# A change to a kernel

A Trainium2 kernel in Tile for eight cores. Each change is traced through the code before it is run; then its result is given, and at the end why.

## The inputs

From the reference program:

~~~python
D_MODEL = 1024
BATCH = 1
SEQ = 512
DEPTH = 2
HEAD_DIM = 64
HEADS_PER_GROUP = 4
GROUP_WIDTH = HEADS_PER_GROUP * HEAD_DIM
N_MIXERS = 4
D_MIX = N_MIXERS * GROUP_WIDTH
MLA_Q_RANK = 192
MLA_KV_RANK = 128
MLA_NOPE_DIM = HEAD_DIM
MLA_ROPE_DIM = 32
MLA_V_DIM = HEAD_DIM
ROPE_THETA = 10000.0
Q_BLOCK = 128
MOBA_BLOCK = 256
MOBA_TOPK = 3
MOBA_Q_CHUNK = 32
CONV_WIDTH = 31
NUM_BUCKETS = 32
MAX_DISTANCE = 1024
NORM_EPS = 1e-6
COLS_MLA = MLA_Q_RANK + MLA_KV_RANK + MLA_ROPE_DIM
COLS_SB = 3 * GROUP_WIDTH
COLS_MOBA = 3 * GROUP_WIDTH
COLS_CONV = 2 * GROUP_WIDTH
COLS_GATE = D_MIX
D_IN_PROJ = COLS_MLA + COLS_SB + COLS_MOBA + COLS_CONV + COLS_GATE
SPLITS = [COLS_MLA, COLS_MLA + COLS_SB, COLS_MLA + COLS_SB + COLS_MOBA,
          COLS_MLA + COLS_SB + COLS_MOBA + COLS_CONV]
kernel_name = "hymba_mla_stickbreak_moba_conformer"
_drawn_inputs = setup_float32
def setup_float32(seed: int = 0) -> dict:
    key = jax.random.key(0)
    ks = jax.random.split(key, 16)
    f32 = jnp.float32
    def nrm(k, shape, fan_in):
        return jax.random.normal(k, shape, f32) * (fan_in ** -0.5)
    def gain(k, shape):
        return 1.0 + 0.05 * jax.random.normal(k, shape, f32)
    return {
        "x": jax.random.normal(ks[0], (BATCH, SEQ, D_MODEL), f32),
        "pre_norm_g": gain(ks[1], (DEPTH, D_MODEL)),
        "w_in": nrm(ks[2], (DEPTH, D_MODEL, D_IN_PROJ), D_MODEL),
        "mla_q_norm_g": gain(ks[3], (DEPTH, MLA_Q_RANK)),
        "mla_w_uq": nrm(ks[4], (DEPTH, MLA_Q_RANK, HEADS_PER_GROUP * (MLA_NOPE_DIM + MLA_ROPE_DIM)), MLA_Q_RANK),
        "mla_kv_norm_g": gain(ks[5], (DEPTH, MLA_KV_RANK)),
        "mla_w_ukv": nrm(ks[6], (DEPTH, MLA_KV_RANK, HEADS_PER_GROUP * (MLA_NOPE_DIM + MLA_V_DIM)), MLA_KV_RANK),
        "rel_bias": 0.2 * jax.random.normal(ks[7], (NUM_BUCKETS, HEADS_PER_GROUP), f32),
        "conv_dw_w": nrm(ks[8], (DEPTH, CONV_WIDTH, GROUP_WIDTH), CONV_WIDTH),
        "conv_dw_b": 0.02 * jax.random.normal(ks[9], (DEPTH, GROUP_WIDTH), f32),
        "conv_ln_g": gain(ks[10], (DEPTH, GROUP_WIDTH)),
        "conv_ln_b": 0.02 * jax.random.normal(ks[11], (DEPTH, GROUP_WIDTH), f32),
        "conv_pw_w": nrm(ks[12], (DEPTH, GROUP_WIDTH, GROUP_WIDTH), GROUP_WIDTH),
        "conv_pw_b": 0.02 * jax.random.normal(ks[13], (DEPTH, GROUP_WIDTH), f32),
        "w_out": nrm(ks[14], (DEPTH, D_MIX, D_MODEL), D_MIX),
        "post_norm_g": gain(ks[15], (DEPTH, D_MODEL)),
    }
def setup_float32(seed=0):
    import zlib
    import numpy as np
    out = dict(_drawn_inputs(seed))
    spreads = {}
    factors = {'mla_q_norm_g': 6.989,
     'mla_kv_norm_g': 3.938,
     'conv_ln_b': 3.807,
     'conv_dw_b': 2.779,
     'conv_pw_b': 3.793}
    for name, (base, spread) in spreads.items():
        noise = np.random.default_rng([zlib.crc32(name.encode()), seed]).standard_normal(out[name].shape)
        drawn = base * np.exp(spread * noise) if base else spread * noise
        out[name] = __import__('jax').numpy.asarray(drawn.astype(out[name].dtype))
    for name, factor in factors.items():
        out[name] = (out[name] * factor).astype(out[name].dtype)
    return out
def setup_inputs():
    return {k: jnp.asarray(v).astype(jnp.bfloat16) for k, v in setup_float32(0).items()}
~~~

## The kernel

This version passes the check below.

~~~python
import contextlib
import math
import types
import numpy as np
import concourse.bass as bass
from concourse import mybir
BF = mybir.dt.bfloat16
F32 = mybir.dt.float32
F32R = mybir.dt.float32r
ACT = mybir.ActivationFunctionType
OP = mybir.AluOpType
AX = mybir.AxisListType
GROUPS = [list(range(8))]
EPS = 1e-6
NEG = -30000.0
ORDERS = ((
    "hq cast K kT Q CV qT SM kmr cem ce zcm KN VM km UQ xg nmb zc XS G vml x4 r12 qm TAP Pb qmr gem MS sp "
    "cvs ge CT V csrc nma tc Db Pa bst CUM vsm crs Da MT cn AT PTbA PTbD ST sg aT PVO cv2 PTaA oas2 "
    "PVS csem GC oas1 cse PTaD to gecm PVM gec sT obs PW tm OP1 sgc yc OP2 ym OP3 "
), (
    "hq CV Q cem ce K qT xg XS kmr kT VM x4 UQ SM vml qm r12 KN nmb TAP km G cvs qmr Pb zcm CT Db zc "
    "MS csrc gem tc V nma bst Pa sp vsm crs ge cn MT Da ST CUM PTbD cv2 PTbA AT csem aT sg PVO PTaD "
    "PTaA oas2 PVS cse oas1 PVM obs to sT tm PW OP1 yc ym OP2 OP3 "
))
BUCKET_STARTS = [1, 2, 3, 4, 5, 6, 7, 8, 9, 10, 11, 12, 13, 14, 15, 16,
                 21, 27, 35, 46, 59, 77, 99, 128, 166, 216, 280, 363, 470]
def input_shard_spec():
    return {"x": (None, ("core_a", "core_b", "hbm"), None)}
def bf16_array(a):
    import ml_dtypes
    return np.asarray(a, np.float32).astype(ml_dtypes.bfloat16)
def constants():
    p = np.arange(128)
    ident = np.eye(128)
    anti = np.eye(128)[::-1]
    neg_tri = -(p[:, None] >= p[None, :]).astype(np.float32)
    neg_one = -np.ones((128, 128))
    pair = ((p[:, None] % 64) == (p[None, :] % 64)).astype(np.float32) / 1024.0
    per_half = []
    for hf in range(2):
        row = 64 * (p // 32) + p % 32 + 32 * hf
        sb = np.concatenate(
            [np.where(128 * kb + p[:, None] < row[None, :], 0.0, NEG) for kb in range(2)], 1)
        k = np.arange(256)
        ml = np.where(k[None, :] <= row[:, None], 0.0, NEG)
        per_half.append(np.concatenate([anti, neg_tri, neg_one, sb, ml], 1))
    cb = bf16_array(np.stack(per_half))
    freqs = (10000.0 ** (-np.arange(16, dtype=np.float32) / 16)).astype(np.float32)
    ang = np.arange(512, dtype=np.float32)[:, None] * freqs[None, :]
    cos, sin = np.cos(ang).astype(np.float32), np.sin(ang).astype(np.float32)
    cf = np.zeros((8, 128, 320), np.float32)
    scale = 96 ** -0.5
    for r in range(8):
        hf = r % 2
        c, s = cos[64 * r:64 * r + 64], sin[64 * r:64 * r + 64]
        cf[r, 64:96, 0:64] = np.concatenate([c, c], 1).T
        cf[r, 96:128, 0:64] = np.concatenate([-s, s], 1).T
        q = np.arange(256)
        row = 64 * (q // 32) + q % 32 + 32 * hf
        cf[r, 64:96, 64:320] = np.concatenate([cos[row], cos[row]], 1).T * scale
        cf[r, 96:128, 64:320] = np.concatenate([-sin[row], sin[row]], 1).T * scale
    d = 511 - np.arange(1024)
    bucket = np.searchsorted(np.array(BUCKET_STARTS), np.maximum(d, 0), side="right")
    onehot = np.zeros((33, 1024), np.float32)
    for i in range(1024):
        onehot[bucket[i] if d[i] >= 0 else 32, i] = 1.0
    sel = np.zeros((128, 4, 9))
    for r in range(4):
        for g in range(8):
            if 4 * g + r <= 30:
                sel[30 - 4 * g - r, r, g] = 1.0
        sel[31, r, 8] = 1.0
    eye4 = (p[:, None] % 32 == np.arange(32)[None, :]).astype(np.float32)
    return cb, cf, bf16_array(onehot), bf16_array(
        np.concatenate([ident, pair, sel.reshape(128, 36), eye4], 1))
def kernel(tc, ins, outs):
    nc = tc.nc
    cb_np, cf_np, oh_np, ip_np = constants()
    cb_dram = nc.inline_tensor(cb_np, "const_bf")
    cf_dram = nc.inline_tensor(cf_np, "const_f32")
    ip_dram = nc.inline_tensor(ip_np, "const_ident")
    oh_dram = nc.inline_tensor(oh_np, "const_onehot")
    bvec = nc.dram_tensor("bias_vec", [4096], BF)
    spid = nc.sync.partition_id()
    sh, shf = spid // 2, spid % 2
    tpid = nc.tensor.partition_id()
    thf = tpid % 2
    ppid = nc.gpsimd.partition_id()
    phf = ppid % 2
    w_in, w_out = ins["w_in"], ins["w_out"]
    with tc.sbuf_pool(name="sb", bufs=1) as sb, \
            tc.psum_pool(name="ps", bufs=1) as pp, contextlib.ExitStack() as stack:
        def st(name, shape, dt=BF):
            return sb.tile(shape, dt, name=name)
        def tmp(name, shape, dt=BF):
            return sb.tile(shape, dt, name=name, tag=name)
        def bank(b, dt=F32):
            return pp.tile([128, 512 if dt == F32 else 1024], dt, name=f"bank{b}", tag=f"b{b}")
        def order(inst, after, sync=True):
            cls = mybir.DependencyClass.Sync if sync else mybir.DependencyClass.NoSync
            tc.add_manual_dep(inst.ins, after.ins.name,
                              mybir.DependencyInfo(cls, mybir.DependencyReason.DATA), reason="order")
        def load(out, in_, after=None, eng=None):
            d = (eng or nc.sync).dma_start(out=out, in_=in_)
            if after is not None:
                order(d, after)
            return d
        class InOrder:
            def __init__(self, eng):
                self.eng, self.last = eng, None
            def follow(self, inst):
                if self.last is not None:
                    order(inst, self.last, sync=False)
                self.last = inst
                return inst
            def __getattr__(self, name):
                call = getattr(self.eng, name)
                return lambda *a, **k: self.follow(call(*a, **k))
        pe, pool, vec, act = (InOrder(e) for e in (nc.tensor, nc.gpsimd, nc.vector, nc.scalar))
        xb = st("xb", [128, 512])
        for half in (1, 0):
            load(out=xb[64 * half:64 * half + 64, :], in_=ins["x"][0][:, 512 * half:512 * half + 512],
                 eng=nc.scalar if half else nc.sync)
        ip = st("ip", [128, 324])
        nc.sync.dma_start(out=ip[:], in_=ip_dram[:, :])
        ident, pair_b = ip[:, 0:128], ip[:, 128:256]
        cb_src = cb_dram[bass.ds(shf, 1)].rearrange("o p n -> (o p) n")
        cb = st("cb", [128, 896])
        anti = cb[:, 0:128]
        neg_tri, neg_one = cb[:, 128:256], cb[:, 256:384]
        sb_mask = cb[:, 384:640].rearrange("p (k q) -> p k q", k=2)
        ml_mask = cb[:, 640:896]
        cf = st("cf", [128, 320], F32)
        junkw = st("junkw", [128, 512])
        x4 = st("x4", [128, 544])
        epst = st("epst", [128, 1], F32)
        pool.memset(junkw[:], 0.0)
        pair = st("pair", [128, 128], F32)
        vec.tensor_copy(pair[:], pair_b)
        def warm(n):
            w = bank(7)
            for _ in range(n):
                pe.matmul(w[:], junkw[:, 0:128], junkw[:], start=True, stop=True)
        warm(5)
        gpre = st("gpre", [128, 2, 512])
        gpost = st("gpost", [128, 2, 512])
        def load_gain(t, src, l, after=None):
            for half in range(2):
                a = src[l:l + 1, 512 * half:512 * half + 512]
                load(out=t[64 * half:64 * half + 64, l], in_=bass.AP(
                    tensor=a.tensor, offset=a.offset, ap=[[0, 64], [1, 512]]), after=after,
                     eng=nc.sync if after or not half else nc.scalar)
        load_gain(gpre, ins["pre_norm_g"], 0)
        nc.scalar.preload_act_table_set("natural_log_exp_and_others")
        def load_gains(after):
            for half in range(2):
                a = ins["post_norm_g"][:, 512 * half:512 * half + 512]
                load(out=gpost[64 * half:64 * half + 64], in_=bass.AP(
                    tensor=a.tensor, offset=a.offset, ap=[[0, 64], [1024, 2], [1, 512]]), after=after)
            load_gain(gpre, ins["pre_norm_g"], 1, after)
        dwraw = st("dwraw", [32, 2, 32])
        oh = sb.tile([33, 1024], BF, name="oh", tag="yn")
        relb = st("relb", [33, 4])
        vec.memset(relb[32:33, :], NEG)
        wms = [st(f"wm{l}", [128, 8, 384]) for l in range(2)]
        wqkvs = [st(f"wqkv{l}", [128, 8, 3, 2, 64]) for l in range(2)]
        wcs = [st(f"wc{l}", [128, 8, 2, 32]) for l in range(2)]
        wghs = [st(f"wgh{l}", [128, 8, 3, 64]) for l in range(2)]
        wgcs = [st(f"wgc{l}", [128, 8, 256]) for l in range(2)]
        wos = [st(f"wo{l}", [128, 8, 1024]) for l in range(2)]
        def wi(l):
            return w_in[l].rearrange("(c p) n -> p c n", p=128)
        def load_wm(l, after=None):
            wm = wms[l]
            load(out=wm[:, :, 0:352], in_=wi(l)[:, :, 0:352], after=after)
        def swap_wm(l):
            wm = wms[l]
            pool.tensor_copy(wm[:, :, 352:368], wm[:, :, 336:352])
            pool.tensor_copy(wm[:, :, 368:384], wm[:, :, 320:336])
        def load_qkv(l, i, after=None):
            for m in range(2):
                d = load(out=wqkvs[l][:, :, i, m, :],
                         in_=wi(l)[:, :, bass.ds(352 + 768 * m + 256 * i + sh * 64, 64)], after=after)
            return d
        def load_wc(l, after=None):
            for i in range(2):
                d = load(out=wcs[l][:, :, i, :], in_=wi(l)[:, :, bass.ds(1888 + 256 * i + spid * 32, 32)],
                         after=after)
            return d
        def load_wg(l, after=None):
            for m in range(3):
                load(out=wghs[l][:, :, m], in_=wi(l)[:, :, bass.ds(2400 + 256 * m + sh * 64, 64)], after=after)
        def load_wgc(l, after=None):
            load(out=wgcs[l][:], in_=wi(l)[:, :, 3168:3424], after=after)
        def load_wo(l, after, parts=range(4)):
            for n in parts:
                if n < 2:
                    load(out=wos[l][64 * n:64 * n + 64, 0:4, :],
                         in_=w_out[l][256 * n + 256:256 * n + 512].rearrange("(h d) n -> d h n", d=64),
                         after=after)
                else:
                    c, row = ((6, 768), (4, 0))[n - 2]
                    load(out=wos[l][:, c:c + 2, :],
                         in_=w_out[l][row:row + 256].rearrange("(c p) n -> p c n", p=128), after=after)
        load_wm(0)
        load_qkv(0, 1)
        glat = st("glat", [128, 2, 3])
        load(out=glat[:, :, 0], in_=ins["mla_q_norm_g"][:, 0:128].rearrange("o p -> p o"), eng=nc.gpsimd)
        load(out=glat[0:64, :, 1], in_=ins["mla_q_norm_g"][:, 128:192].rearrange("o p -> p o"), eng=nc.gpsimd)
        load(out=glat[:, :, 2], in_=ins["mla_kv_norm_g"][:, :].rearrange("o p -> p o"), eng=nc.gpsimd)
        load(out=cf[:], in_=cf_dram[bass.ds(spid, 1)].rearrange("o p n -> (o p) n"))
        pool.memset(x4[:, 0:32], 0.0)
        pool.memset(epst[:], EPS)
        load(out=dwraw[0:31], in_=ins["conv_dw_w"][:, :, bass.ds(ppid * 32, 32)].rearrange("l t c -> t l c"),
             eng=nc.gpsimd)
        load(out=dwraw[31:32], eng=nc.gpsimd,
             in_=ins["conv_dw_b"][:, bass.ds(ppid * 32, 32)].rearrange("(o l) c -> o l c", o=1))
        load(out=relb[0:32, :], in_=ins["rel_bias"][:, :], eng=nc.gpsimd)
        load(out=oh[:], in_=oh_dram[:, :], eng=nc.gpsimd)
        uqa = st("uqa", [128, 2, 96])
        uqb = st("uqb", [64, 2, 96])
        uq = ins["mla_w_uq"]
        ukv = st("ukv", [128, 2, 128])
        bv = sb.tile([4, 1024], BF, name="bv", tag="ge")
        hank = st("hank", [128, 2, 512])
        lnp = st("lnp", [128, 2, 2, 2])
        lnpf = st("lnpf", [128, 2, 2, 2], F32)
        wpw = st("wpw", [128, 2, 2, 256])
        pwb = st("pwb", [128, 2, 2])
        def bias_table():
            for i in range(2):
                ps = bank(5 + 2 * i)
                pe.matmul(ps[0:4, :], relb[:], oh[:, 512 * i:512 * i + 512], start=True, stop=True)
                (vec.tensor_copy if i else act.copy)(bv[:, 512 * i:512 * i + 512], ps[0:4, :])
        def store_bias(after):
            d = load(out=bvec[:].rearrange("(h n) -> h n", h=4), in_=bv[:])
            order(d, after, sync=False)
        def load_hank():
            for pb in range(4):
                a = bvec[bass.ds(sh * 1024 + 32 + 64 * pb - 32 * shf, 1)]
                load(out=hank[32 * pb:32 * pb + 32], in_=bass.AP(
                    tensor=a.tensor, offset=a.offset, ap=[[1, 32], [256, 2], [1, 512]]))
        def load_mla(after):
            load(out=uqa[:], in_=uq[:, 0:128, bass.ds(sh * 96, 96)].rearrange("l r n -> r l n"), after=after)
            load(out=uqb[:], in_=uq[:, 128:192, bass.ds(sh * 96, 96)].rearrange("l r n -> r l n"), after=after)
            load(out=ukv[:], in_=ins["mla_w_ukv"][:, :, bass.ds(sh * 128, 128)].rearrange("l r n -> r l n"),
                 after=after)
        def load_small(after):
            small = [(lnp[:, n], src.rearrange("l (c p) -> p l c", p=128))
                     for n, src in enumerate((ins["conv_ln_g"], ins["conv_ln_b"]))]
            small.append((pwb[:], ins["conv_pw_b"].rearrange("l (c p) -> p l c", p=128)))
            small.append((wpw[:].rearrange("p l c n -> p (l c) n"),
                          ins["conv_pw_w"].rearrange("l (c p) n -> p (l c) n", p=128)))
            for out, in_ in small:
                load(out=out, in_=in_, after=after)
        ident_r = st("ident_r", [128, 128], F32R)
        vec.tensor_copy(ident_r[:], ident)
        ones = st("ones", [128, 128])
        vec.memset(ones[:], 1.0)
        ones15 = st("ones15", [128, 128])
        vec.memset(ones15[:], 1.5)
        wuqa = st("wuqa", [128, 2, 128], F32R)
        wuqb = st("wuqb", [64, 2, 128], F32R)
        wukv = st("wukv", [128, 2, 128], F32R)
        def cast_mla():
            for dst, src in ((wuqa, uqa), (wuqb, uqb)):
                pool.tensor_copy(dst[:, :, 0:96], src[:])
                pool.tensor_copy(dst[:, :, 96:112], src[:, :, 80:96])
                pool.tensor_copy(dst[:, :, 112:128], src[:, :, 64:80])
            pool.tensor_copy(wukv[:], ukv[:])
        dwts = [st(f"dwt{l}", [128, 9], F32) for l in range(2)]
        wdw = [st(f"wdw{l}", [128, 8, 32]) for l in range(2)]
        def taps_table():
            ps = bank(3)
            for l in range(2):
                for r in range(4):
                    pe.matmul(ps[32 * r:32 * r + 32, 9 * l:9 * l + 9], dwraw[:, l, :],
                              ip[0:32, 256 + 9 * r:265 + 9 * r], start=True, stop=True,
                              tile_position=(0, 32 * r))
            for l in range(2):
                vec.tensor_copy(dwts[l][:], ps[:, 9 * l:9 * l + 9])
            for l in range(2):
                pool.tensor_tensor(wdw[l][:], ip[:, 292:324].unsqueeze(1).to_broadcast([128, 8, 32]),
                                   dwts[l][:, 0:8].unsqueeze(2).to_broadcast([128, 8, 32]), OP.mult)
        def rsqrt(out, in_):
            act.activation(out, in_, ACT.Ln, bias=epst[0:out.shape[0], :])
            act.activation(out, out, ACT.Exp, scale=-0.5)
        def rstd_pair(name, ss):
            ps = bank(3)
            pe.matmul(ps[:, 0:1], pair[:], ss, start=True, stop=True)
            r = tmp(name, [128, 1], F32)
            rsqrt(r[:], ps[:, 0:1])
            return r
        def sum_squares(name, src):
            junk = tmp("sqjunk", [128, 512])
            ss = tmp(name, [128, 1], F32)
            act.activation(junk[:], src, ACT.Square, accum_out=ss[:])
            return ss
        hgs_all = [[st(f"hg{l}{i}", [128, 4, 8, 64]) for i in range(2)] for l in range(2)]
        lgs = [st(f"lg{l}", [128, 3, 8, 64], F32R) for l in range(2)]
        cgs = [st(f"cg{l}", [64, 8, 32]) for l in range(2)]
        obgs = [st(f"obg{l}", [64, 8, 32]) for l in range(2)]
        oags = [st(f"oag{l}", [128, 8, 32]) for l in range(2)]
        xalls = [st(f"xall{i}", [128, 8, 256]) for i in range(2)]
        every = hgs_all[0] + hgs_all[1] + lgs + cgs + obgs + oags + xalls
        evt = st("evt", [1, 16])
        cc = stack.enter_context(
            tc.collective(replica_groups=GROUPS, shared_outs=[t[:] for t in every], sems=14))
        slots = list(cc.sems)
        def broadcast(dst, src, pattern, how):
            recv = slots.pop(0)
            with tc.high_priority():
                inc = cc.remote_dma_broadcast_einops(dst, src, remote_sem=recv, **{how: pattern})
                pool.follow(cc.last_trigger)
                cc.wait_inc(recv, inc, acquire=[dst])
                e = pool.memset(evt[0:1, len(slots):len(slots) + 1], 0.0)
            return e
        stats = [st(f"stat{q}", [128, 4], F32) for q in range(2)]
        vec.memset(stats[1][:], 0.0)
        wrow = [4 * (k % 2) + k // 2 for k in range(8)]
        def mm(*a, **k):
            k["skip_group_check"] = True
            return pe.matmul(*a, **k)
        def sig_min(e, v):
            vec.tensor_scalar(e, v, -40.0, None, OP.max)
        def sig_act(e):
            act.activation(e, e, ACT.Exp, scale=-1.0)
            act.activation(e, e, ACT.Ln, bias=1.0)
            act.activation(e, e, ACT.Exp, scale=-1.0)
        def times(out, a, b):
            vec.tensor_tensor(out, a, b, OP.mult)
        xcur = xb[:]
        for l in range(2):
            wm, wqkv, wc, wgh, wgc, wo = wms[l], wqkvs[l], wcs[l], wghs[l], wgcs[l], wos[l]
            if l == 0:
                junk = tmp("yg", [128, 512], F32)
                act.activation(junk[:], xcur, ACT.Square, accum_out=stats[0][:, 3:4])
                rstd = rstd_pair("prs", stats[0][:, 3:4])
                warm(3)
            h = tmp("h", [128, 512], F32R)
            tps = (bank(2), bank(4))
            hgs = hgs_all[l]
            hts = []
            htl = tmp("htl", [128, 8, 64])
            halves = [slice(256 * i, 256 * i + 256) for i in range(2)]
            for cols in halves:
                vec.scalar_tensor_tensor(h[:, cols], xcur[:, cols], rstd[:], gpre[:, l, cols],
                                               OP.mult, OP.mult)
            for i, cols in enumerate(halves):
                for j in (2 * i, 2 * i + 1):
                    mm(tps[i][:, 128 * (j % 2):128 * (j % 2) + 128], h[:, 128 * j:128 * j + 128], ident_r[:],
                       start=True, stop=True)
                ht = st(f"ht{l}{i}", [128, 4, 64])
                (act.copy if i else vec.tensor_copy)(
                    ht[:].rearrange("p c r -> p (c r)"), tps[i][:, 0:256])
                e_h = broadcast(hgs[i][:], ht[:], "R p c a -> S p c R a", how="repeat")
                hts.append(ht)
            for i in range(2):
                vec.tensor_tensor(
                    htl[:, 4 * i:4 * i + 4].rearrange("p c r -> p (c r)"), tps[i][:, 0:256],
                    hts[i][:].rearrange("p c r -> p (c r)"), OP.subtract)
            def own(k):
                return hts[k // 4][:, k % 4, :]
            def full(k):
                return hgs[k // 4], k % 4
            if l == 0:
                swap_wm(0)
                warm(2)
            else:
                load_wg(1, e_h)
            sg, sgc = tmp("sg", [128, 384]), tmp("sgc", [128, 128])
            gec = tmp("gec", [128, 128], F32)
            def gate_mm(b):
                gcp = bank(b)
                for o in range(2):
                    for k in range(8):
                        mm(gcp[:, 64 * o:64 * o + 64], wgc[:, wrow[k], 128 * o:128 * o + 128], own(k),
                           start=k == 0, stop=k == 7)
                return gcp
            def gate_pre():
                sig_min(gec[:], gcp[:, 0:128])
                sig_act(gec[:])
                times(sgc[:], gcp[:, 0:128], gec[:])
            lat = bank(6)
            latv = lat[:, 0:192].rearrange("p (s r) -> p s r", s=3)
            pieces = ((0, 0, 0, 128), (2, 0, 192, 320), (1, 0, 128, 192), (1, 64, 320, 384))
            for n in range(2):
                for s, p0, c0, c1 in pieces:
                    p1 = p0 + c1 - c0
                    for k in range(8):
                        mm(latv[p0:p1, s, :], wm[:, wrow[k], c0:c1], htl[:, k, :] if n else own(k),
                           start=n == 0 and s == 0 and k == 0, stop=k == 7 and n == 1,
                           tile_position=(0, p0))
            lsq = tmp("lsq", [128, 3, 64])
            act.activation(lsq[:], latv, ACT.Square)
            if l:
                gcp = gate_mm(5)
            else:
                warm(1)
            lst = bank(4)
            mm(lst[:, 0:64], ones[:], lsq[:, 0, :], start=True, stop=False)
            mm(lst[:, 0:64], ones[0:64, :], lsq[0:64, 1, :], start=False, stop=True)
            mm(lst[:, 64:128], ones15[:], lsq[:, 2, :], start=True, stop=True)
            if l == 0:
                taps_table()
                bias_table()
                store_bias(e_h)
                load_qkv(0, 0, after=e_h)
                load_wc(0, after=e_h)
                load(out=cb[:], in_=cb_src[:, :], after=e_h)
                load_mla(e_h)
                load_hank()
            lrs = tmp("lrs", [128, 2, 64], F32)
            lts = st(f"lts{l}", [128, 3, 64], F32R)
            pool.memset(lts[96:128, 1, :].bitcast(F32), 0.0)
            k1 = tmp("k1", [96, 64], F32)
            k2 = tmp("k2", [96, 64], F32)
            vec.tensor_tensor(k1[64:96, :], latv[64:96, 1, :], cf[64:96, 0:64], OP.mult)
            vec.tensor_tensor(k2[64:96, :], latv[96:128, 1, :], cf[96:128, 0:64], OP.mult)
            vec.tensor_tensor(lts[64:96, 1, :], k1[64:96, :], k2[64:96, :], OP.add)
            act.activation(lrs[:].rearrange("p s r -> p (s r)"), lst[:, 0:128], ACT.Ln,
                                 bias=epst[:], scale=1.0 / 192)
            act.activation(lrs[:], lrs[:], ACT.Exp, scale=-0.5)
            for s, n, r in ((0, 128, 0), (1, 64, 0), (2, 128, 1)):
                vec.scalar_tensor_tensor(lts[0:n, s, :], latv[0:n, s, :], glat[0:n, l, s:s + 1],
                                               lrs[0:n, r, :], OP.mult, OP.mult)
            lg = lgs[l]
            e_l = broadcast(lg[:], lts[:], "R p s a -> S p s R a", how="repeat")
            if l == 0:
                load_wg(0, e_l)
                load_qkv(0, 2, after=e_l)
                load_small(e_l)
                load_wgc(0, after=e_l)
                load_wo(0, e_l, (0, 1))
            else:
                gate_pre()
                load_wo(1, e_l, (0, 1, 2))
            hq = tmp("hq", [128, 8, 256])
            def moba_mask(s, t):
                n = 512 if t else 256
                mm(s[:, 0:n], anti, hank[:, 1 - t, 0:n], start=False, stop=True)
            def mla_mask(s, t):
                mm(s[:, 256 * t:256 * t + 256], ident, ml_mask, start=False, stop=True)
            class Softmax:
                def __init__(self, tag):
                    self.tag = tag
                def maxes(self):
                    self.nm = tmp(f"nm{self.tag}", [128, 2], F32)
                    for t, s in enumerate(self.s):
                        vec.tensor_reduce(self.nm[:, t:t + 1], s, AX.X, OP.max, negate=True)
                def exps(self):
                    self.rs = tmp(f"rs{self.tag}", [128, 2], F32)
                    self.P = tmp(f"P{self.tag}", [128, 768])
                    for t, (s, lo, n) in enumerate(zip(self.s, (0, 256), (256, 512))):
                        act.activation(self.P[:, lo:lo + n], s, ACT.Exp,
                                       bias=self.nm[:, t:t + 1], accum_out=self.rs[:, t:t + 1])
                def norm(self):
                    vec.reciprocal(self.rs[:], self.rs[:])
                    self.D = tmp(f"D{self.tag}", [128, 2, 128])
                    vec.tensor_tensor(self.D[:], ident.unsqueeze(1).to_broadcast([128, 2, 128]),
                                      self.rs[:].unsqueeze(2).to_broadcast([128, 2, 128]), OP.mult)
                def transposes(self, banks):
                    P, D = self.P, self.D
                    self.pa, self.pb = bank(banks[0]), bank(banks[1])
                    for kb in range(2):
                        mm(self.pa[:, 256 * kb:256 * kb + 128], P[:, 128 * kb:128 * kb + 128], D[:, 0, :],
                           start=True, stop=True)
                        mm(self.pa[:, 256 * kb + 128:256 * kb + 256], P[:, 256 + 128 * kb:384 + 128 * kb],
                           D[:, 1, :], start=True, stop=True)
                    for kb in range(2, 4):
                        mm(self.pb[:, 128 * (kb - 2):128 * (kb - 1)], P[:, 256 + 128 * kb:384 + 128 * kb],
                           D[:, 1, :], start=True, stop=True)
                    self.PT = tmp(f"PT{self.tag}", [128, 768])
                def copy_a(self):
                    act.copy(self.PT[:, 0:512], self.pa[:])
                def copy_b(self):
                    vec.tensor_copy(self.PT[:, 512:768], self.pb[:, 0:256])
            def pv(b, v, PT):
                o = bank(b)
                for kb in range(4):
                    for t in range(2):
                        if kb < 2:
                            src = PT[:, 256 * kb + 128 * t:256 * kb + 128 * t + 128]
                        elif t:
                            src = PT[:, 256 + 128 * kb:384 + 128 * kb]
                        else:
                            continue
                        mm(o[64 * t:64 * t + 64, 0:128], v(kb), src, start=kb == 0,
                           stop=kb == (3 if t else 1), tile_position=(0, 64 * t))
                return o
            def gated(dst, o, m):
                for t in range(2):
                    times(dst[:, 4 * t:4 * t + 4].rearrange("p s a -> p (s a)"), o[64 * t:64 * t + 64, 0:128],
                          sg[64 * t:64 * t + 64, 128 * m:128 * m + 128])
            v = types.SimpleNamespace()
            moba, mla = Softmax("b"), Softmax("a")
            kT, qT = tmp("kT", [128, 512]), tmp("qT", [128, 256])
            ce, xg = tmp("ce", [128, 128], F32), tmp("xg", [128, 128])
            zns = (512, 256)
            zcs = [tmp(f"zc{i}", [128, n], F32) for i, n in enumerate(zns)]
            sps = [tmp(f"sp{i}", [128, n]) for i, n in enumerate(zns)]
            km, qm = tmp("km", [96, 512], F32R), tmp("qm", [96, 256], F32R)
            r1, r2 = tmp("r1", [96, 256], F32), tmp("r2", [96, 256], F32)
            vml, vsm = tmp("vml", [128, 4, 64]), tmp("vsm", [128, 4, 2, 64])
            cvs, aT = tmp("cvs", [128, 128]), tmp("aT", [128, 768])
            ge = tmp("gate", [128, 384], F32)
            bst, bag, crs = tmp("bst", [64, 6], F32), tmp("bag", [64, 2], F32), tmp("crs", [64, 1], F32)
            cn = tmp("cn", [64, 256])
            cv2, cse = tmp("cv2", [128, 2, 64], F32), tmp("cse", [128, 128], F32)
            cv2f = cv2[:].rearrange("p c r -> p (c r)")
            sT, yc, ym = (tmp(n, [128, 2, 64]) for n in ("sT", "yc", "ym"))
            csrc, oas, obs = (st(f"{n}{l}", [p, 8, 32]) for n, p in (("csrc", 64), ("oas", 128), ("obs", 64)))
            cg, oag, obg = cgs[l], oags[l], obgs[l]
            cgf = cg[:].rearrange("p r c -> p (r c)")
            ya = oag[:].rearrange("p (c f) a -> p c (f a)", c=4)
            chunks = [(ya[:, c, :], c) for c in range(4)] + [(yc[:, c, :], 6 + c) for c in range(2)] + \
                [(ym[:, c, :], 4 + c) for c in range(2)]
            def zreg(kb, t):
                if kb < 2:
                    return v.z[0][:, 256 * kb + 128 * t:256 * kb + 128 * t + 128]
                return v.z[1][:, 128 * (kb - 2):128 * (kb - 2) + 128]
            def spreg(kb, t):
                if kb < 2:
                    return sps[0][:, 256 * kb + 128 * t:256 * kb + 128 * t + 128]
                return sps[1][:, 128 * (kb - 2):128 * (kb - 2) + 128]
            class Step:
                def K():
                    v.kps = bank(2)
                    for k in range(8):
                        hg, kk = full(k)
                        mm(v.kps[:], wqkv[:, wrow[k], 1].rearrange("p m d -> p (m d)"), hg[:, kk],
                           start=k == 0, stop=k == 7)
                def kT():
                    act.copy(kT[:], v.kps[:])
                def Q():
                    v.qps = bank(3)
                    for k in range(8):
                        hg, kk = full(k)
                        mm(v.qps[:, 0:256], wqkv[:, wrow[k], 0].rearrange("p m d -> p (m d)"),
                           hg[:, kk, :, bass.ds(thf * 32, 32)], start=k == 0, stop=k == 7)
                def qT():
                    act.mul(qT[:], v.qps[:, 0:256], 0.125)
                def hq():
                    for i in range(2):
                        pool.tensor_copy(hq[:, 4 * i:4 * i + 4].rearrange("p c (r a) -> p c r a", r=8),
                                         hgs[i][:, :, :, bass.ds(phf * 32, 32)])
                def CV():
                    v.cp = bank(4)
                    for i in (1, 0):
                        for k in range(8):
                            hg, kk = full(k)
                            for j in range(4):
                                mm(v.cp[32 * j:32 * j + 32, 128 * i:128 * i + 128], wc[:, wrow[k], i, :],
                                   hg[:, kk, 2 * j:2 * j + 2, :], start=k == 0, stop=k == 7,
                                   tile_position=(0, 32 * j))
                def cem():
                    sig_min(ce[:], v.cp[:, 128:256])
                def ce():
                    sig_act(ce[:])
                def xg():
                    times(xg[:], v.cp[:, 0:128], ce[:])
                def SM():
                    v.z = (bank(0), bank(1))
                    moba.s = (bank(5)[:, 0:256], bank(6)[:])
                    def sb(kb):
                        ks = kT[0:64, 128 * kb:128 * kb + 128]
                        out, t0 = (v.z[0][:, 256 * kb:256 * kb + 256], 0) if kb < 2 else (zreg(kb, 1), 128)
                        mm(out, ks, qT[0:64, t0:256], start=kb in (0, 2), stop=False, tile_position=(0, 0))
                    def mo(t):
                        mm(moba.s[t], qT[64:128, 128 * t:128 * t + 128], kT[64:128, 0:256 + 256 * t],
                           start=True, stop=False, tile_position=(64, 0))
                    for fn, n in ((sb, 0), (mo, 1), (sb, 1), (sb, 2), (mo, 0), (sb, 3)):
                        fn(n)
                    for kb in range(4):
                        mm(zreg(kb, kb // 2), ident, sb_mask[:, kb % 2, :], start=False, stop=False)
                    for t in (1, 0):
                        n = 256 + 256 * t
                        mm(moba.s[t], anti, hank[:, 1 - t, 0:n], start=False, stop=True)
                def zcm():
                    for zc, z, n in zip(zcs, v.z, zns):
                        vec.tensor_scalar(zc[:], z[:, 0:n], 30.0, None, OP.min)
                def zc():
                    for zc in zcs:
                        act.activation(zc[:], zc[:], ACT.Exp)
                        act.activation(zc[:], zc[:], ACT.Ln, bias=1.0)
                def sp():
                    for sp, zc, z, n in zip(sps, zcs, v.z, zns):
                        vec.tensor_tensor(sp[:], z[:, 0:n], zc[:], OP.max)
                nmb, Pb, Db = moba.maxes, moba.exps, moba.norm
                def UQ():
                    v.ups = getattr(v, "ups", None) or bank(3)
                    mm(v.ups[:, 0:256], wuqa[:, l, :], lg[:, 0, :, bass.ds(thf * 32, 32)], start=True, stop=False)
                    mm(v.ups[:, 0:256], wuqb[:, l, :], lg[0:64, 1, :, bass.ds(thf * 32, 32)], start=False,
                       stop=True)
                def KN():
                    v.knp = bank(2)
                    mm(v.knp[:], wukv[:, l, :], lg[:, 2], start=True, stop=True)
                def VM():
                    v.ups = getattr(v, "ups", None) or bank(3)
                    for t in range(4):
                        mm(v.ups[:, 256 + 64 * t:320 + 64 * t],
                           lg[:, 2, 2 * t:2 * t + 2, :].rearrange("p r a -> p (r a)"),
                           wukv[:, l, 64:128], start=True, stop=True)
                def kmr():
                    pool.tensor_copy(km[64:96, :].rearrange("p (r a) -> p r a", r=8), lg[64:96, 1])
                def km():
                    act.copy(km[0:64, :], v.knp[0:64, :])
                def qm():
                    act.mul(qm[0:64, :], v.ups[0:64, 0:256], 96 ** -0.5)
                def r12():
                    vec.tensor_tensor(r1[64:96, :], v.ups[64:96, 0:256], cf[64:96, 64:320], OP.mult)
                    vec.tensor_tensor(r2[64:96, :], v.ups[96:128, 0:256], cf[96:128, 64:320], OP.mult)
                def qmr():
                    vec.tensor_tensor(qm[64:96, :], r1[64:96, :], r2[64:96, :], OP.add)
                def vml():
                    vec.tensor_copy(vml[:], v.ups[:, 256:512].rearrange("p (t d) -> p t d", t=4))
                def XS():
                    v.xs = bank(4)
                    mm(v.xs[:, 0:4], junkw[:, 0:128], junkw[:, 0:4], start=True, stop=False)
                    for j in range(4):
                        for r in range(4):
                            n = min(128, 512 - 128 * j - r)
                            mm(v.xs[32 * r:32 * r + 32, 128 * j + r:128 * j + r + n],
                               ident[:, 32 * j:32 * j + 32], xg[:, 0:n], start=False, stop=j == 3,
                               tile_position=(0, 32 * r))
                def x4():
                    vec.tensor_copy(x4[:, 32:544], v.xs[:])
                def TAP():
                    v.cv = bank(4)
                    for g in range(8):
                        for j in range(4):
                            c0 = 32 + 128 * j - 4 * g
                            mm(v.cv[32 * j:32 * j + 32, 0:128], wdw[l][:, g, :], x4[:, c0:c0 + 128],
                               start=g == 0, stop=g == 7, tile_position=(0, 32 * j))
                def cvs():
                    act.activation(cvs[:], v.cv[:, 0:128], ACT.Identity, bias=dwts[l][:, 8:9])
                def CT():
                    v.ctp = bank(4, BF)
                    for i in range(2):
                        pe.transpose(v.ctp[0:64, 128 * i:128 * i + 128], cvs[:, 64 * i:64 * i + 64], ident)
                def csrc():
                    vec.tensor_copy(
                        csrc[:].rearrange("p (j i) c -> p i j c", i=2),
                        v.ctp[0:64, 0:256].rearrange("p (i j c) -> p i j c", i=2, j=4))
                def cast():
                    cast_mla()
                def tc():
                    e = broadcast(cg[:], csrc[:], "R p S a -> S p R a", how="rearrange")
                    if l == 0:
                        load_wo(0, e, (2, 3))
                        load_gains(e)
                        load_qkv(1, 0, after=e)
                    else:
                        load_wo(1, e, (3,))
                def V():
                    v.vps = bank(5)
                    for t in range(4):
                        for k in range(8):
                            hg, kk = full(k)
                            mm(v.vps[:, 128 * t:128 * t + 128],
                               hg[:, kk, 2 * t:2 * t + 2, :].rearrange("p r a -> p (r a)"),
                               wqkv[:, wrow[k], 2].rearrange("p m d -> p (m d)"), start=k == 0, stop=k == 7)
                def vsm():
                    vec.tensor_copy(vsm[:].rearrange("p t m d -> p (t m d)"), v.vps[:])
                def MS():
                    mla.s = (bank(3)[:, 0:256], bank(2)[:])
                    for t, s in enumerate(mla.s):
                        mm(s, qm[:, 128 * t:128 * t + 128], km[:, 0:256 + 256 * t], start=True, stop=False)
                        mm(s[:, 256 * t:256 * t + 256], ident, ml_mask, start=False, stop=True)
                nma, Pa, Da = mla.maxes, mla.exps, mla.norm
                def CUM():
                    za, zb = v.z
                    mm(za[:, 0:256], neg_tri, sps[0][:, 0:256], start=False, stop=False)
                    mm(za[:, 0:256], neg_one, sps[0][:, 256:512], start=False, stop=False)
                    mm(za[:, 256:512], neg_tri, sps[0][:, 256:512], start=False, stop=False)
                    for kb in range(2):
                        for k2 in (2, 3):
                            mm(zreg(kb, 1), neg_one, spreg(k2, 1), start=False, stop=k2 == 3)
                    mm(zb[:, 0:256], neg_tri, sps[1][:], start=False, stop=False)
                    mm(zb[:, 0:128], neg_one, sps[1][:, 128:256], start=False, stop=True)
                def aT():
                    act.activation(aT[:, 0:512], v.z[0][:], ACT.Exp)
                    act.activation(aT[:, 512:768], v.z[1][:, 0:256], ACT.Exp)
                def MT():
                    moba.transposes((6, 5))
                PTbA, PTbD = moba.copy_a, moba.copy_b
                def AT():
                    mla.transposes((2, 3))
                PTaA, PTaD = mla.copy_a, mla.copy_b
                def G():
                    v.gp = bank(7)
                    for m in (1, 2, 0):
                        for k in range(8):
                            for t in range(2):
                                mm(v.gp[64 * t:64 * t + 64, 128 * m:128 * m + 128], wgh[:, wrow[k], m],
                                   hq[:, k, 128 * t:128 * t + 128], start=k == 0, stop=k == 7,
                                   tile_position=(0, 64 * t))
                def gem():
                    sig_min(ge[:], v.gp[:, 0:384])
                def ge():
                    sig_act(ge[:])
                def sg():
                    times(sg[:], v.gp[:, 0:384], ge[:])
                def PVS():
                    v.osb = pv(0, lambda kb: vsm[:, kb, 0, :], aT)
                def PVO():
                    v.omo = pv(6, lambda kb: vsm[:, kb, 1, :], moba.PT)
                def PVM():
                    v.oml = pv(1, lambda kb: vml[:, kb, :], mla.PT)
                def oas1():
                    gated(oas[0:64], v.osb, 1)
                def oas2():
                    gated(oas[64:128], v.omo, 2)
                def to():
                    broadcast(oag[:], oas[:], "R p S a -> S p R a", how="rearrange")
                def obs():
                    gated(obs[:], v.oml, 0)
                def tm():
                    e = broadcast(obg[:], obs[:], "R p S a -> S p R a", how="rearrange")
                    if l == 0:
                        load_wm(1, after=e)
                        load_qkv(1, 1, after=e)
                        load_wc(1, after=e)
                        load_wgc(1, after=e)
                        load_qkv(1, 2, after=e)
                        swap_wm(1)
                def bst():
                    vec.bn_stats(bst[:], cgf)
                    vec.bn_aggr(bag[:], bst[:])
                def crs():
                    rsqrt(crs[:], bag[:, 1:2])
                def cn():
                    vec.tensor_scalar(cn[:], cgf, bag[:, 0:1], crs[:], OP.subtract, OP.mult)
                    if l == 0:
                        vec.tensor_copy(lnpf[:], lnp[:])
                def ST():
                    v.stp = bank(4, BF)
                    for c in range(2):
                        pe.transpose(v.stp[:, 64 * c:64 * c + 64], cn[:, 128 * c:128 * c + 128],
                                     ident[0:64, 0:64])
                def cv2():
                    for c in range(2):
                        vec.tensor_scalar(cv2[:, c, :], v.stp[:, 64 * c:64 * c + 64], lnpf[:, 0, l, c:c + 1],
                                          lnpf[:, 1, l, c:c + 1], OP.mult, OP.add)
                def csem():
                    sig_min(cse[:], cv2f)
                def cse():
                    sig_act(cse[:])
                def sT():
                    pool.tensor_tensor(sT[:].rearrange("p c r -> p (c r)"), cv2f, cse[:], OP.mult)
                def GC():
                    v.gcp = gate_mm(6)
                def gecm():
                    sig_min(gec[:], v.gcp[:, 0:128])
                def gec():
                    sig_act(gec[:])
                def sgc():
                    times(sgc[:], v.gcp[:, 0:128], gec[:])
                def PW():
                    v.pw = bank(4)
                    for o in range(2):
                        for c in range(2):
                            mm(v.pw[:, 64 * o:64 * o + 64], wpw[:, l, c, 128 * o:128 * o + 128], sT[:, c, :],
                               start=c == 0, stop=c == 1)
                def yc():
                    for o in range(2):
                        vec.scalar_tensor_tensor(yc[:, o, :], v.pw[:, 64 * o:64 * o + 64], pwb[:, l, o:o + 1],
                                                 sgc[:, 64 * o:64 * o + 64], OP.add, OP.mult)
                def ym():
                    obv = obg[:].rearrange("p (g o f) a -> p g o (f a)", g=2, o=2)
                    for o in range(2):
                        vec.tensor_copy(ym[64 * o:64 * o + 64], obv[:, :, o, :])
                def OP1():
                    v.yps = (bank(2), bank(5))
                    out_proj(0, 4)
                def OP2():
                    out_proj(4, 6)
                def OP3():
                    out_proj(6, 8)
                def W():
                    warm(2)
            def out_proj(lo, hi):
                for q in range(2):
                    for n in range(lo, hi):
                        y, c = chunks[n]
                        for half in range(2):
                            c0 = 512 * half + 256 * q
                            mm(v.yps[q][64 * half:64 * half + 64, 0:256], y, wo[:, c, c0:c0 + 256],
                               start=n == 0, stop=n == 7, tile_position=(0, 64 * half))
            for name in ORDERS[l].split():
                if "." in name:
                    name, part = name.split(".")
                getattr(Step, name)()
            yps = v.yps
            junks = [tmp(f"sqjunk{n}", [128, 256]) for n in range(3)]
            yg = tmp("yg", [128, 512], F32)
            def squares(src, q, c):
                act.activation(junks[c // 2][:], src, ACT.Square, accum_out=stats[q][:, c:c + 1])
            def scaled(q):
                vec.tensor_tensor(yg[:, halves[q]], yps[q][:, 0:256], gpost[:, l, halves[q]], OP.mult)
                if l == 0:
                    vec.tensor_tensor_reduce(junks[2][:], yg[:, halves[q]], xcur[:, halves[q]], 2.0, 0.0,
                                             OP.mult, OP.add, stats[q][:, 1:2])
            def pooled(c0, c1, b=3):
                ps = bank(b)
                for q in range(2):
                    mm(ps[:, 0:c1 - c0], pair[:], stats[q][:, c0:c1], start=q == 0, stop=q == 1)
                return ps
            scaled(0)
            squares(yps[1][:, 0:256], 1, 0)
            scaled(1)
            squares(yps[0][:, 0:256], 0, 0)
            warm(3)
            sp_ = pooled(0, 1)
            r = tmp("yr", [128, 1], F32)
            if l == 0:
                for q in range(2):
                    squares(yg[:, halves[q]], q, 2)
                rsqrt(r[:], sp_[:, 0:1])
                warm(1)
                sp_ = pooled(1, 4, 4)
                warm(6)
                spc = tmp("spc", [128, 3], F32)
                vec.tensor_copy(spc[:], sp_[:, 0:3])
                spe = tmp("spe", [128, 1], F32)
                vec.tensor_scalar(spe[:], spc[:, 2:3], EPS, None, OP.add)
                tt = tmp("ytt", [128, 1], F32)
                vec.scalar_tensor_tensor(tt[:], spc[:, 1:2], r[:], spc[:, 0:1], OP.mult, OP.add)
                rstd = tmp("yrstd", [128, 1], F32)
                act.activation(rstd[:], tt[:], ACT.Ln, bias=spe[:], scale=r[:])
                act.activation(rstd[:], rstd[:], ACT.Exp, scale=-0.5)
            else:
                rsqrt(r[:], sp_[:, 0:1])
            xn = st(f"xn{l}", [128, 512], F32 if l == 0 else BF)
            for cols in halves:
                vec.scalar_tensor_tensor(xn[:, cols], yg[:, cols], r[:], xcur[:, cols], OP.mult, OP.add)
            xcur = xn[:]
        for i in range(2):
            xall = xalls[i]
            broadcast(xall[:], xcur[:, 256 * i:256 * i + 256], "R p f -> S p R f", how="repeat")
            for half in range(2):
                lo = 512 * half + 256 * i
                nc.sync.dma_start(out=outs[0][0][:, lo:lo + 256].rearrange("(r p) d -> p r d", p=64),
                                  in_=xall[64 * half:64 * half + 64])
~~~

## The check

Each version is built for the chip and then run in the instruction-level simulator with its race detector on. The run must end, and the outputs must be finite and agree with the reference within bounds. A version can fail by a data race, a semaphore race, a deadlock, NaN or inf, wrong values, a read of memory that it has not written, or a refusal by the build. The simulator fills memory that was never written with NaN and refuses most reads of bytes that still belong to an earlier tile. Tile gives a tile its slot at its first write; tiles of one tag take their slots in the order in which the code first writes them, while other ready work may be reordered; a deadlock over slots is found when the kernel is built.

## Change 1, to the kernel above

~~~diff
--- before.py
+++ after.py
@@ -232,9 +232,8 @@
                 ps = bank(5 + 2 * i)
                 pe.matmul(ps[0:4, :], relb[:], oh[:, 512 * i:512 * i + 512], start=True, stop=True)
                 (vec.tensor_copy if i else act.copy)(bv[:, 512 * i:512 * i + 512], ps[0:4, :])
-        def store_bias(after):
-            d = load(out=bvec[:].rearrange("(h n) -> h n", h=4), in_=bv[:])
-            order(d, after, sync=False)
+        def store_bias():
+            act.dma_start(out=bvec[:].rearrange("(h n) -> h n", h=4), in_=bv[:])
         def load_hank():
             for pb in range(4):
                 a = bvec[bass.ds(sh * 1024 + 32 + 64 * pb - 32 * shf, 1)]
@@ -404,7 +403,6 @@
             if l == 0:
                 taps_table()
                 bias_table()
-                store_bias(e_h)
                 load_qkv(0, 0, after=e_h)
                 load_wc(0, after=e_h)
                 load(out=cb[:], in_=cb_src[:, :], after=e_h)
@@ -421,6 +419,8 @@
             act.activation(lrs[:].rearrange("p s r -> p (s r)"), lst[:, 0:128], ACT.Ln,
                                  bias=epst[:], scale=1.0 / 192)
             act.activation(lrs[:], lrs[:], ACT.Exp, scale=-0.5)
+            if l == 0:
+                store_bias()
             for s, n, r in ((0, 128, 0), (1, 64, 0), (2, 128, 1)):
                 vec.scalar_tensor_tensor(lts[0:n, s, :], latv[0:n, s, :], glat[0:n, l, s:s + 1],
                                                lrs[0:n, r, :], OP.mult, OP.mult)
@@ -431,10 +431,9 @@
                 load_qkv(0, 2, after=e_l)
                 load_small(e_l)
                 load_wgc(0, after=e_l)
-                load_wo(0, e_l, (0, 1))
             else:
                 gate_pre()
-                load_wo(1, e_l, (0, 1, 2))
+                load_wo(1, e_l, (0, 1))
             hq = tmp("hq", [128, 8, 256])
             def moba_mask(s, t):
                 n = 512 if t else 256
@@ -647,11 +646,10 @@
                 def tc():
                     e = broadcast(cg[:], csrc[:], "R p S a -> S p R a", how="rearrange")
                     if l == 0:
-                        load_wo(0, e, (2, 3))
+                        load_wo(0, e)
                         load_gains(e)
-                        load_qkv(1, 0, after=e)
                     else:
-                        load_wo(1, e, (3,))
+                        load_wo(1, e, (2, 3))
                 def V():
                     v.vps = bank(5)
                     for t in range(4):
@@ -720,6 +718,7 @@
                     if l == 0:
                         load_wm(1, after=e)
                         load_qkv(1, 1, after=e)
+                        load_qkv(1, 0, after=e)
                         load_wc(1, after=e)
                         load_wgc(1, after=e)
                         load_qkv(1, 2, after=e)
~~~

### Trace

1. The diff, hunk by hunk.
   - `store_bias` loses its `after` argument, and its DMA moves from `nc.sync` through `load` to `act.dma_start`. The `order(d, after, sync=False)` edge goes. Buffers: `bv` (SBUF [4, 1024], tag "ge") and `bvec` (DRAM, 4096 bf16).
   - The call `store_bias(e_h)` is removed from between `bias_table()` and `load_qkv(0, 0, after=e_h)`.
   - A new `if l == 0: store_bias()` stands after the second activation on `lrs`.
   - `load_wo(0, e_l, (0, 1))` is removed; layer 1's call shrinks from `(0, 1, 2)` to `(0, 1)`.
   - In `Step.tc`, layer 0 loads all four parts of `wos[0]` and drops `load_qkv(1, 0, after=e)`; layer 1 loads `(2, 3)`.
   - In `Step.tm`, `load_qkv(1, 0, after=e)` is added after `load_qkv(1, 1, after=e)`.

2. Legality of `act.dma_start`. `InOrder.__getattr__` fetches `nc.scalar.dma_start`, calls it, and passes the result to `follow`, which uses `inst.ins` and `self.last.ins`, as for other instructions. The passing code already issues DMAs from `nc.scalar` (the first half of `xb`). The Trainium skill's page on DMA says that a plain copy issued from ACT is an HWDGE copy. Source and destination are both bf16, so there is no cast. Source [4, 1024] and destination `bvec` seen as "h n" with h=4 have equal shapes. The operand is legal.

3. Who writes `bv` before the store reads it? `bias_table()` runs in the earlier `if l == 0:` block: i=0 writes columns 0..511 with `act.copy` from bank 5, i=1 writes 512..1023 with `vec.tensor_copy` from bank 7. Both precede `store_bias()` in the code, and Tile tracks the read after write. Tag "ge" is used only by `bv`; the later gate tile is `ge = tmp("gate", ...)`, with tag "gate". The source of the store is sound.

4. Who reads `bvec`, and where does that read now stand? The only reader is `load_hank`, with `a = bvec[bass.ds(sh * 1024 + 32 + 64 * pb - 32 * shf, 1)]` and a pattern `[[1, 32], [256, 2], [1, 512]]`. The diff does not touch its call. After the change the layer-0 block reads: `taps_table()`, `bias_table()`, `load_qkv(0, 0, after=e_h)`, `load_wc(0, after=e_h)`, the load of `cb`, `load_mla(e_h)`, `load_hank()`. Next come `lrs`, `lts`, the memset, `k1`, `k2`, the two `lrs` activations, and only then `store_bias()`. So the code issues the reader ahead of the writer; before the change the order was the reverse.

5. Does any other write to `bvec` come earlier? `bvec = nc.dram_tensor("bias_vec", [4096], BF)` gives it no initial data, unlike the `nc.inline_tensor` constants. The name occurs at its declaration, in `store_bias` and in `load_hank`. There is no other writer, and `store_bias` runs once, at l=0. At the point of `load_hank()` no instruction before it in the code has written any element.

6. Trips of the loop, for core 0 (sh=0, shf=0): pb=0 starts at element 32, pb=2 at 160, pb=3 at 224. The last element at pb=3 is 224 + 31 + 256 + 511 = 1022, inside the first head's 1024. For core 7 (sh=3, shf=1), pb=0 starts at 3072 + 32 - 32 = 3072 and pb=3 ends at 3072 + 32 + 192 - 32 + 798 = 4062, below 4096. The addresses are in bounds; only the contents are missing.

7. Can dependency tracking still put the store first? Tile derives its edges from the order of accesses in the code. With the four reads first and the write later, the edge is a write after read: the store waits for the `hank` loads. No manual edge goes the other way, since `load_hank` passes no `after`, and the edges `InOrder` adds to the store only place it behind earlier ACT work. If DRAM accesses are ordered in this way, every schedule reads before the write.

8. Suppose instead that DRAM accesses were not tracked. The store would be on ACT and the loads on SP, with no semaphore between them, and that would be a race. In the version before the change both DMAs were on SP with no manual edge between them; the Trainium skill's DMA page says two DMAs on one queue are not ordered by it, and a dependent one needs the completion semaphore. That version passes with the race detector on, so the store-to-load wait likely came from tracking. The reading of step 7 holds, and the race is not the expected form.

9. Does the new wait on the ACT queue close a cycle? The store waits for the `hank` loads on SP. Earlier SP loads wait for `e_h`, a memset behind the receipt of the `ht` broadcasts. Those broadcasts are sent before the `lat` matmuls and need nothing from the ACT instructions behind the store. No cycle.

10. Where do the unwritten bytes go? `hank` takes all four partition blocks of 32 from `bvec`. `Step.SM` runs `mm(moba.s[t], anti, hank[:, 1 - t, 0:n], start=False, stop=True)` for t=1 with n=512 and t=0 with n=256. The unwritten fill, NaN in the simulator, would enter the moba scores, then `moba.maxes`, `Pb`, `PVO` and `oas2`. Nothing later reloads `hank`, so layer 1 would meet the same.

11. The weight moves. For layer 0, `load_wo(0, e)` takes the default `range(4)`: n=0 and n=1 fill chunks 0..3 on partitions 0..63 and 64..127, n=2 fills chunks 6..7, n=3 chunks 4..5. All eight are written in `tc`, and both orders place "tc" before "OP1". For layer 1, `(0, 1)` and then `(2, 3)` give the same cover. These close.

12. `load_qkv(1, 0, after=e)` now stands in layer 0's `tm`. The reader of `wqkvs[1]` index 0 is `Q` in layer 1, after `tm` in the code. `wqkvs[l]` is a separate tile per layer, so no earlier reader is overwritten. This closes too. `e` is the memset after `tm`'s receipt, as for its neighbours.

13. Weighing. The weight moves, the ACT issue and the possible cycle are clean. The fault is certain: `load_hank()` is issued before the only write of `bvec`, and tracking turns the pair into a write after read. The first thing met is a DMA that reads DRAM never written; a NaN in the moba scores is the consequence, and a race is possible only if DRAM were untracked, which step 8 contradicts. The forecast is a failure by a read of unwritten memory, with NaN as the next likeliest name for it.

Verdict before the run: it reads memory that it has not written, or goes out of bounds (chance of passing: 3 in 100).

### Result

The version produced NaN or inf.

~~~text
concourse.bass_interp.WorkerFailure: Worker process crashed during simulation: 1 (exit code 1), 4 (exit code 1), 8 (exit code 1)
Worker 1 raised bass_rust.NonfiniteError: bias_vec has 32768 nan elements, 100%
(The other workers' errors are in this exception's `raised`, and on stderr.)
~~~

## Trying a fix

Steps 4, 5 and 13 found this fault. Worker 1 names `bias_vec`, the tensor `load_hank()` reads before its only write; 32768 is likely 8 cores times 4096 elements. The reader must follow `store_bias()`, which keeps the store's new place on ACT.

~~~diff
--- before.py
+++ after.py
@@ -408,5 +408,4 @@
                 load(out=cb[:], in_=cb_src[:, :], after=e_h)
                 load_mla(e_h)
-                load_hank()
             lrs = tmp("lrs", [128, 2, 64], F32)
             lts = st(f"lts{l}", [128, 3, 64], F32R)
@@ -422,4 +421,5 @@
             if l == 0:
                 store_bias()
+                load_hank()
             for s, n, r in ((0, 128, 0), (1, 64, 0), (2, 128, 1)):
                 vec.scalar_tensor_tensor(lts[0:n, s, :], latv[0:n, s, :], glat[0:n, l, s:s + 1],
~~~

The four `hank` loads now follow the only write of `bvec` in the code, so tracking makes them wait for the store. They still precede `Step.SM` and the loads behind `e_l`. The store waits for the `bv` copies and earlier ACT work, none of which needs `hank`, so no cycle appears. A second fault hidden by the NaN, perhaps in the moved weight loads, is the small remaining risk. Chance of passing: 93 in 100.

The patched version passed the check.

The pass confirms that reading `bvec` after its store removes the fault; no chip ran the patched version. It cures the fault. "32768 is likely 8 cores times 4096 elements" is false: one `hank` load reads 32 × 2 × 512 = 32768, while `bvec` has 4096. The patch gives up the early place of the `hank` loads on SP. Restoring the early `store_bias()` would also mend it, but would give up the store's move.

## Why change 1 failed

Tile takes dependencies from the order of accesses in the code, as its tracking works: a read written ahead of the only write never waits for it. In the kernel before the change, `store_bias(e_h)` stood ahead of `load_hank()`, and that order protected the loads.

A chip would be harmed too (not run): the bias and causal mask would be whatever those DRAM bytes held.

The trace in hindsight. The forecast of a failure and its cause were right; the class it put first was not the reported one, NaN or inf. Steps 4 and 5 decided it. The forecast named the event as a read of unwritten memory; the message reports the same event as NaN in `bias_vec`, at the source of the load and not later in the moba scores of step 10.

Step 2 is loose in a detail: "the first half of `xb`". The scalar queue takes `half` = 1, rows 64 to 127.

Steps 9 and 12 wrongly place the memsets `e_h` and `e` behind a receipt. `cc.wait_inc` only declares the coming count, and later accesses of `acquire=[dst]` wait for it. The memset follows `cc.last_trigger` through `pool.follow` and writes `evt`, not `dst`, so it stands behind the Pool trigger of the send and not behind the arrival of the data. The finding of no cycle does not depend on this.

Step 8 inferred DRAM tracking from the passing kernel. The patched version, with the store on ACT and the loads on SP, passes with no manual edge, which supports it. The ACT issue and weight moves of steps 2, 11 and 12 remain in the patched version, so those doubts are settled for the simulator. The wait of step 9, of the store for the loads, is reversed there, so that run does not test it.

To carry over. When a change moves the store of a DRAM scratch tensor later in Tile code, or a load of it earlier, find every load of that tensor and check that it still follows, in code order, the store whose data it needs; tracking keeps that order and cannot restore a lost one.
